# A change to a kernel

A Trainium2 kernel in raw Bass. Each change is traced through the code before it is run; then its result is given, and at the end why.

## The inputs

From the reference program:

~~~python
D_MODEL = 1024
BATCH = 1
SEQ = 1024
DEPTH = 1
CTX_LEN = 256
GRID_W = 64
GDN_HEADS = 4
GDN_DK = 128
GDN_DV = 128
GDN_CONV = 5
GDN_CHUNK = 64
DIFF_HEADS = 4
DIFF_DK = 64
DIFF_DV = 2 * DIFF_DK
Q_BLOCK = 128
ROPE_THETA = 10000.0
D_MIX = GDN_HEADS * GDN_DV + DIFF_HEADS * DIFF_DV
GDN_QK = GDN_HEADS * GDN_DK
GDN_QKV = 2 * GDN_QK + GDN_HEADS * GDN_DV
GDN_Z = GDN_HEADS * GDN_DV
GDN_GATES = 2 * GDN_HEADS
GDN_COLS = GDN_QKV + GDN_Z + 2 * GDN_GATES
DIFF_QK = DIFF_HEADS * 2 * DIFF_DK
DIFF_COLS = 2 * DIFF_QK + DIFF_HEADS * DIFF_DV
IN_COLS = GDN_COLS + DIFF_COLS
MOE_GROUPS = 4
EXPERTS_PER_GROUP = 8
N_EXPERTS = MOE_GROUPS * EXPERTS_PER_GROUP
TOPK_IN_GROUP = 2
D_EXPERT = 512
EXPERT_BLOCK = 128
LN_EPS = 1e-5
NORM_EPS = 1e-6
kernel_name = 'hybrid_gdn_diffattn_hmoe_block'
~~~

The reference program's inputs, by name, type and shape:

~~~text
x: float32 [1, 1024, 1024]
c: float32 [1, 1024]
ctx: float32 [1, 256, 1024]
c_ctx: float32 [1024]
w_ada: float32 [1, 1024, 6144]
b_ada: float32 [1, 6144]
w_in: float32 [1, 1024, 3600]
conv_w: float32 [1, 5, 1536]
gdn_a_log: float32 [1, 2, 4]
gdn_dt_bias: float32 [1, 2, 4]
gdn_norm_w: float32 [1, 128]
diff_lambda: float32 [1, 4, 64]
diff_norm_w: float32 [1, 128]
w_out: float32 [1, 1024, 1024]
ln1_g: float32 [1, 1024]
ln1_b: float32 [1, 1024]
w_router_group: float32 [1, 1024, 4]
b_router_group: float32 [1, 4]
w_router_expert: float32 [1, 1024, 32]
b_router_expert: float32 [1, 32]
w_expert_gate: float32 [1, 32, 1024, 512]
w_expert_up: float32 [1, 32, 1024, 512]
w_expert_down: float32 [1, 32, 512, 1024]
ln2_g: float32 [1, 1024]
ln2_b: float32 [1, 1024]
~~~

## The kernel

This version passes the check below. Parts that the changes do not touch are left out, as marked.

~~~python
import math
from contextlib import ExitStack, contextmanager
import numpy as np
import concourse.bass as bass
from concourse import mybir
F32 = mybir.dt.float32
I32 = mybir.dt.int32
F32R = mybir.dt.float32r
ALU = mybir.AluOpType
ACT = mybir.ActivationFunctionType
AX = mybir.AxisListType.X
P = 128
D = 1024
KD = D // P
SEQ, CTX = 1024, 256
TL, TC = SEQ // P, CTX // P
TT = TL + TC
TOK = SEQ + CTX
# ... lines 19 to 21 left out
NC = 512
CONV = 5
NMOD = 6 * D
NG, NE, EG = 4, 32, 8
DE = 512
SUB = 32
SUBS = P // SUB
QUADS = 2 * SEQ // P + NE // SUBS
BLOCKS = QUADS * SUBS
RANKS = BLOCKS + 4
PLAN_EXPERT, PLAN_QUADS, PLAN_EXPERTS, PLAN_BLOCKS = 0, NE, NE + 1, NE + 2
PLAN = PLAN_BLOCKS + 1
# ... lines 34 to 39 stand in the diff
LN_EPS, NORM_EPS = 1e-5, 1e-6
LAM_INIT = 0.8 - 0.6 * math.exp(0.0)
GDN_GATES_AT = 4 * HD
DIFF_AT = GDN_GATES_AT + 16
TAIL_AT = [DIFF_AT + HD, DIFF_AT, DIFF_AT + 2 * HD, 3 * HD]
BIG = 1.0e30
GATE_KINDS = 5
G_DECAY, G_NEGC, G_EGC, G_ETOT, G_TAIL = range(GATE_KINDS)
LEVELS32 = 5
class Link:
    def __init__(self, eng, sem):
        self.eng, self.sem, self.base, self.n = eng, sem, 0, 0
# ... lines 52 to 66 left out
class Machine:
    def __init__(self, nc, dram):
        self.nc, self.dram = nc, dram
        self.top, self.limit = 16512, 229312
        self.high = 229312 - 4 * (H * TOK + TT * HD + TT * 16)
        self.psum = nc.alloc_psum_tensor("psum", [P, 8 * NC], F32)
        self.keep = {}
    def sb(self, name, shape, dt=F32):
        size = 4 * int(np.prod(shape[1:]))
        t = self.nc.alloc_sbuf_tensor_at(name, shape, dt, offset=self.top)
        self.top += -(-size // 32) * 32
        assert self.top <= self.limit, f"{name} ends at {self.top}"
        return t
    def bank(self, b, n=NC, at=0):
        return self.psum[:, b * NC + at:b * NC + at + n]
    def sem(self, name, lasting=False):
        s = self.nc.alloc_semaphore(name)
        if not lasting:
            self.phase_sems.append(s)
        return s
    def scratch(self, name, shape, dt=F32):
        self.dram[name] = self.nc.dram_tensor(name, shape, dt, kind="Internal").ap()
        return self.dram[name]
def split_product(nc, out, x, w, first, final):
    for n, (a, b) in enumerate(((x[0], w[0]), (x[1], w[0]), (x[0], w[1]))):
        last = nc.tensor.matmul(out, a, b, start=(first and n == 0), stop=(final and n == 2))
    return last
def one(ap, i):
    return ap[bass.ds(i, 1)]
# ... lines 96 to 99 left out
def layer_norm_stats(nc, dve, link, st, mv, src, plain=False):
    for c in range(2):
        last = nc.vector.bn_stats(st[:, c, :], src[:, c * NC:(c + 1) * NC])
    link(last, plain=plain)
# ... lines 104 to 107 left out
class Modulation:
    def __init__(self, m, g, bank, ring, part):
        self.m, self.g, self.bank, self.ring, self.part = m, g, bank, ring, part
        self.loaded = [m.sem(f"ada_loaded{g}_{u}") for u in range(len(ring))]
        self.product, self.kept, self.turned, self.cols_kept = (
            m.sem(f"ada_{n}{g}") for n in ("product", "kept", "turned", "cols_kept"))
        self.w = m.dram["w_ada"].rearrange("(k p) (g n) -> g k p n", p=P, n=GW)
    def load(self, sp, k):
        u, n = k % len(self.ring), k // len(self.ring)
        if n:
            sp.wait_ge(self.product, k - len(self.ring) + 1)
        sp.dma_start(self.ring[u][:, :], self.w[self.g, k]).then_inc(self.loaded[u], 16)
    def multiply(self, pe, k):
        m, u, n = self.m, k % len(self.ring), k // len(self.ring)
        pe.wait_ge(self.loaded[u], 16 * n + 16)
# ... lines 123 to 130 left out
    def turn(self, pe, chunks, banks):
        m = self.m
        pe.wait_ge(self.kept, 1)
        for j in range(4):
            for c in chunks:
                at = 32 * c
                last = m.nc.tensor.matmul(m.bank(banks[c], 2, 2 * j), self.part[at:at + 32, j * P:(j + 1) * P],
                                          m.keep["ident"][at:at + 32, at:at + 2], start=True, stop=True, tile_position=(at, 0))
        last.then_inc(self.turned, 1)
    def keep_columns(self, dve, chunks, banks, first):
        m, modT = self.m, self.m.keep["modT"]
        dve.wait_ge(self.turned, 1)
        for n, c in enumerate(chunks):
            j = first + 4 * n
            last = m.nc.vector.tensor_copy(modT[:, j:j + 4, :], m.bank(banks[c], 8).rearrange("p (j r) -> p j r", r=2))
        last.then_inc(self.cols_kept, 1)
    def scale_columns(self, dve, scale):
        dve.wait_ge(self.cols_kept, 1)
        here = self.m.keep["modT"][:, scale * KD:(scale + 1) * KD, :]
        return self.m.nc.vector.tensor_scalar(here, here, 1.0, None, ALU.add)
def normed_input(m):
    nc, d = m.nc, m.dram
    mask = m.sb("mask", [P, 7, P])
    m.spare = {"masks": (m.top - 4 * 6 * P, m.top)}
    modT = m.sb("modT", [P, 5 * KD, 2])
# ... lines 156 to 158 left out
    m.keep.update(mask=mask, modT=modT, ident=mask[:, 0, :], ones=mask[:, 1, :], tri=[mask[:, 2, :], mask[:, 3, :]],
                  before=mask[:, 4, :], neg=[mask[:, 5, :], mask[:, 6, :]])
    m.keep.update(small=small, eps_ln=small[:, 68:69], eps_norm=small[:, 69:70])
    ident = m.keep["ident"]
    m.scratch("mod_rows", [6, D])
# ... lines 164 to 186 left out
    loaded = [m.sem(f"x_loaded{u}") for u in range(TT)]
# ... lines 188 to 199 left out
    with nc.Block() as block:
        @block.sync
        def _(sp):
            def load(t):
                sp.dma_start(xt[t][:, :], x[t]).then_inc(loaded[t], 16)
            load(0)
            sp.dma_start(craw[:, :, :], d["c_cols"].rearrange("p (k r) -> p k r", r=2)).then_inc(c_loaded, 16)
            sp.dma_start(small[:, :], d["small"]).then_inc(small_loaded, 16)
            load(1)
            sp.dma_start(mask[:, :, :], d["masks"].rearrange("p (s n) -> p s n", n=P)).then_inc(small_loaded, 16)
            for t in range(2, 7):
                load(t)
            for k in range(KD):
                if k < 3:
                    load(7 + k)
                ada.load(sp, k)
# ... lines 216 to 223 left out
        def _(act):
            def deviation(t):
                act.wait_ge(stats, t + 1)
                nc.scalar.activation(sd[t][:, :], mv[t][:, 1:2], ACT.Sqrt, bias=m.keep["eps_ln"]).then_inc(std, 1)
            def norm(t):
                act.wait_ge(shifted, t + 1)
                nc.scalar.activation(xt[t][:, :], xt[t][:, :], ACT.Identity, scale=sd[t][:, :], bias=nb[t][:, :]).then_inc(normed, 1)
# ... lines 231 to 233 left out
            def modulate(k, dst):
                for r, here in STREAMS:
                    last = nc.scalar.activation(dst[:, here], hT[:, k, here], ACT.Identity,
                                                scale=modT[:, KD + k, r:r + 1], bias=modT[:, k, r:r + 1])
# ... lines 238 to 256 left out
        def _(pe):
            def turn(t):
# ... lines 259 to 262 left out
                for k in range(KD):
                    last = nc.tensor.transpose(turned_x(t, k < LOW_K)[:, k % LOW_K, :], xt[t][:, k * P:(k + 1) * P], ident)
# ... lines 265 to 285 left out
        def _(dve):
            link = Link(dve, own)
            def measure(t):
                dve.wait_ge(loaded[t], 16)
# ... lines 290 to 298 left out
            def modulate(k):
                if k >= 2:
                    dve.wait_ge(rested, k - 1)
                for r, here in STREAMS:
                    last = nc.vector.tensor_scalar(h[k % 2][:, here], hT[:, k, here],
                                                   modT[:, KD + k, r:r + 1], modT[:, k, r:r + 1], ALU.mult, ALU.add)
# ... lines 305 to 323 left out
            for k in range(KD):
                if k in BY_ACT:
                    dve.wait_ge(by_act, BY_ACT.index(k) + 1)
                    src = made[k]
                else:
                    modulate(k)
                    src = h[k % 2]
                dve.wait_ge(headed, k + 1)
                nc.vector.tensor_tensor(hT_rest[:, k, :], src[:, :], hT_head[:, k, :], ALU.subtract).then_inc(rested, 1)
# ... lines 333 to 341 left out
def load_head(m, sp, c):
    if c == 0:
        sp.dma_start(m.keep["cw"][:, :], m.dram["conv_cols"]).then_inc(m.keep["cw_loaded"], 16)
    sp.dma_start(m.keep["wm"][c % 2][:, :, :], m.dram["w_in"][:, c * P:(c + 1) * P].rearrange("(k p) n -> p k n", p=P)
                 ).then_inc(m.keep["wm_loaded"][c % 2], 16)
def load_tail(m, sp, g):
    at, loaded = TAIL_AT[g], m.keep["wt_loaded"][g % 2]
    sp.dma_start(m.keep["wt"][g % 2][:, :, 0:NC], m.dram["w_in"][:, at:at + NC].rearrange("(k p) n -> p k n", p=P)).then_inc(loaded, 16)
    if TAIL_AT[g] == DIFF_AT + 2 * HD:
        gates = m.dram["w_in"][:, GDN_GATES_AT:DIFF_AT].rearrange("(k p) n -> p k n", p=P)
        sp.dma_start(m.keep["wt"][g % 2][:, :, NC:], gates).then_inc(loaded, 16)
# ... lines 353 to 355 left out
def delta_inputs(m):
    nc, d, ident, hT_head, hT_rest = (m.nc, m.dram, m.keep["ident"], m.keep["hT_head"], m.keep["hT_rest"])
# ... lines 358 to 378 left out
    raw = [m.sb(f"raw{u}", [P, TT, P]) for u in range(2)]
# ... lines 380 to 392 left out
    QK = 2 * H
# ... lines 394 to 399 left out
    with nc.Block() as block:
# ... lines 401 to 409 left out
        def _(pool):
# ... lines 411 to 414 left out
            for c in range(PARTS):
                u, h = c % 2, c % H
                if c >= H:
                    pool.wait_ge(normed if c < QK else kept, c + 1)
                    src = nrm[u] if c < QK else raw[u]
                    dst = d["k" if c < QK else "v"][:, :, h * P:(h + 1) * P].rearrange("t p n -> p t n")
                    pool.dma_start(dst, src[:, :, :]).then_inc(tok_stored[u], 16)
# ... lines 422 to 428 left out
        def _(pe):
# ... lines 430 to 439 left out
            def turn(c):
                pe.wait_ge(silued, c + 1)
                pe.wait_ge(kept, c)
                for t in range(tiles(c)):
                    at = t * P + (gap if t >= TL else 0)
                    last = nc.tensor.transpose(m.psum[:, 3 * NC + t * P:3 * NC + (t + 1) * P],
                                               act_out[c % 2][:, at:at + P], ident)
                last.then_inc(turned, 1)
            def turn_back(c):
                pe.wait_ge(normed, c + 1)
                for g, t0 in enumerate(range(0, tiles(c), 4)):
# ... lines 451 to 453 left out
                    for t in range(t0, min(t0 + 4, tiles(c))):
                        last = nc.tensor.transpose(m.bank(6 + n % 2, P, (t - t0) * P), nrm[c % 2][:, t, :], ident)
# ... lines 456 to 477 left out
        def _(act):
            for c in range(PARTS + 1):
# ... lines 480 to 485 left out
                if c < PARTS:
# ... lines 487 to 490 left out
                    if c >= H or c < 2:
                        src = m.psum[:, SEQ:TOK] if c >= H else hT_head[:, 0, SEQ:TOK]
                        nc.scalar.activation(padded[u][:, 2 * gap + SEQ:2 * gap + TOK], src, ACT.Copy)
# ... lines 494 to 509 left out
                if c:
# ... lines 511 to 517 left out
                    nc.scalar.activation(raw[u][:, 0:n, :], m.psum[:, 3 * NC:3 * NC + n * P].rearrange("p (t n) -> p t n", n=P),
                                         ACT.Copy).then_inc(kept, 1)
                    if b < QK:
                        act.wait_ge(summed, b + 1)
                        nc.scalar.activation(sd[:, :], ssq[:, :], ACT.Sqrt, bias=m.keep["eps_norm"]).then_inc(rooted, 1)
        @block.vector
        def _(dve):
# ... lines 525 to 534 left out
            for c in range(PARTS):
# ... lines 536 to 555 left out
                if 1 <= c <= QK:
# ... lines 557 to 563 left out
                    link(nc.vector.tensor_tensor(nrm[u][:, 0:n, :], raw[u][:, 0:n, :], raw[u][:, 0:n, :], ALU.mult))
# ... lines 565 to 573 left out
                    nc.vector.tensor_tensor(nrm[u][:, 0:n, :], raw[u][:, 0:n, :], sd[:, 0:n].unsqueeze(2).to_broadcast([P, n, P]),
                                            ALU.mult).then_inc(normed, 1)
    m.top = top
def token_inputs(m):
    nc, d, ident = m.nc, m.dram, m.keep["ident"]
# ... lines 579 to 602 left out
    g_loaded, g_own, folded, softened, gated, sums, rows_kept, rows_stored_, tailed, exped, exped_e, decayed = (
        m.sem("dg_" + n) for n in ("loaded", "own", "folded", "softened", "gated", "sums", "rows_kept", "rows_stored", "tailed", "exped",
                                   "exped_e", "decayed"))
    K, Q, V, Z = range(4)
    PREPARE = 3
    items = [(g, t) for g in range(4) for t in (FIRST_TILES if g == K else range(TT if g == V else TL))]
    ends = [sum(g <= e for g, _ in items) for e in range(4)]
    turning = ends[Q]
    small_loaded = m.sem("d_small_loaded")
    read, roped, turned, turned_kept = (m.sem("d_" + n) for n in ("read", "roped", "turned", "turned_kept"))
    proj, headed, split = (m.keep["d_" + n] for n in ("proj", "headed", "split"))
    kept, stored = m.sem("d_kept"), m.sem("d_stored")
    at = m.high + 4 * H * TOK
    wa = [nc.alloc_sbuf_tensor_at(f"wa_late{u}", [P, GW], F32, offset=at + 4 * GW * u) for u in range(2)]
    parts = [nc.alloc_sbuf_tensor_at("ada_part_late0", [P, PIECE], F32, offset=at + 4 * 2 * GW),
             nc.alloc_sbuf_tensor_at("ada_part_late1", [P, PIECE], F32, offset=at + 4 * (2 * GW + PIECE))]
    ada = [Modulation(m, g + 1, 3, wa, parts[g]) for g in range(2)]
    bias_loaded = [m.sem(f"ada_bias_loaded{g}") for g in range(2)]
    rows_stored, scaled = [m.sem(f"ada_rows_stored{g}") for g in range(2)], m.sem("ada_scaled")
    ADA_ITEMS = [[3, 3, 4, 5, 5, 6, 7, 8], [*range(10, 18)]]
    SHIFTS, SCALES = {2: 7, 3: 4}, {0: 5, 1: 6}
    own = m.sem("d_dve_link")
    stores = [(Q, t) for t in range(TL)] + [(Z, t) for t in range(TL)]
    def gate(k, r):
        return gates[:, :, :].rearrange("p t (k r h) -> p t k r h", k=2, r=2)[:, :, k, r, :]
    def span(g):
        return NC + 16 * (g == V)
    def right_bank(n):
        return m.bank((4, 7)[n % 2], NC + 16 - LEFT)
    def in_turn(before, item, after):
        for n, (g, t) in enumerate(items):
            if n == PREPARE + (ends[g - 1] if g else 0) and g + 1 < 4:
                before(g + 1)
            item(n, g, t)
            if 0 <= n - 2 < turning:
                after(n - 2, *items[n - 2])
    with nc.Block() as block:
        @block.sync
        def _(sp):
            sp.dma_start(rope[:, :, :, :], d["rope"].rearrange("(t p) (f n) -> p t f n", p=P, f=2)).then_inc(small_loaded, 16)
            sp.dma_start(rg[:, :, :, :], d["rep_gates"].rearrange("p (w r h) -> p w r h", w=2, r=2)).then_inc(g_loaded, 16)
            def store(n):
                g, t = stores[n]
                if g == Q:
                    sp.wait_ge(turned_kept, ends[K] + t + 1)
                else:
                    sp.wait_ge(kept, TT + t + 1)
                sp.dma_start(d["dqT" if g == Q else "z"][t], stage[:, :]).then_inc(stored, 16)
            def store_rows(g, chunks, to):
                sp.wait_ge(ada[g].kept, 1)
                for n, c in enumerate(chunks):
                    sp.dma_start(d["mod_rows"][to:to + 1, n * PIECE:(n + 1) * PIECE], parts[g][32 * c:32 * c + 1, :]
                                 ).then_inc(rows_stored[g], 16)
            def load_bias(g):
# ... lines 657 to 662 stand in the diff
                store(n)
            sp.wait_ge(proj, ends[Q])
            load_tail(m, sp, Z)
            sp.wait_ge(roped, turning)
# ... lines 667 to 672 stand in the diff
                for r in range(2):
                    ahead.load_k(sp, r, s)
            sp.dma_start(ahead.compact[:, :, :], d["compact"].rearrange("p (s n) -> p s n", n=P // 4)).then_inc(ahead.compact_loaded, 16)
            for n in range(TL, 2 * TL):
                store(n)
                if n == TL + 4:
                    sp.wait_ge(rows_kept, 1)
                    sp.dma_start(d["gc_rows"].rearrange("r q n -> q r n"), rows[:, :, :]).then_inc(rows_stored_, 16)
                elif n == TL + 5:
                    sp.wait_ge(rows_stored_, 16)
                    for s in range(2):
# ... lines 684 to 690 stand in the diff
            for part in ada:
                for k in range(KD):
                    if part is ada[1] and k < 2:
                        pool.wait_ge(ada[0].product, KD - 1 + k)
                    part.load(pool, k)
            for r in range(2):
                ahead.mask_row(pool, r, 0)
        @block.tensor
        def _(pe):
            def product_in_two(n, x, w, first, final):
                for i, (a, b) in enumerate(((x[0], w[0]), (x[1], w[0]), (x[0], w[1]))):
                    for out, part in ((m.bank(n % 3, LEFT), b[:, 0:LEFT]), (right_bank(n), b[:, LEFT:])):
# ... lines 703 to 741 left out
            def turn(n, g, t):
# ... lines 743 to 745 left out
                for h in range(H):
                    last = nc.tensor.transpose(m.bank(5 + n % 2, P, h * P), rc[:, h * P:(h + 1) * P], ident)
# ... lines 748 to 752 left out
        def _(act):
# ... lines 754 to 765 left out
            def item(n, g, t):
# ... lines 767 to 771 left out
                if g == V and t == 8:
                    act.wait_ge(ada[0].turned, 1)
                    act.wait_ge(rows_stored[0], 32)
                if g == V and t == 9:
                    act.wait_ge(ada[1].turned, 1)
                    act.wait_ge(rows_stored[1], 32)
# ... lines 778 to 789 left out
            def soften():
# ... lines 791 to 795 left out
                nc.scalar.activation(ge[:, :, :, :, :], ge[:, :, :, :, :], ACT.Ln, bias=1.0).then_inc(softened, 1)
# ... lines 797 to 804 left out
            def keep_turned(n, g, t):
                act.wait_ge(turned, n + 1)
                src = m.bank(5 + n % 2)
                if g == K:
                    dst, src = dkT[:, :, t * P:(t + 1) * P], src.rearrange("p (h n) -> p h n", h=H)
                else:
                    free_stage()
                    dst = stage[:, :]
                nc.scalar.activation(dst, src, ACT.Copy).then_inc(turned_kept, 1)
# ... lines 814 to 818 left out
        def _(dve):
# ... lines 820 to 862 left out
            def step_gates():
# ... lines 864 to 867 left out
                for k, dst in ((0, gx[:, B]), (1, gx[:, A])):
                    cp(dst[:, 0, TC:TT, :], gate(k, 0)[:, 0:TL, :])
                    cp(dst[:, 0, 0:TC, :], gate(k, 0)[:, TL:TT, :])
                    for s in range(TT):
                        last = cp(dst[:, 1, s, :], gate(k, 1)[:, TT - 1 - s, :])
# ... lines 873 to 908 left out
class DeltaAhead:
# ... lines 910 to 925 left out
    def load_row(self, sp, r, s):
        row = self.m.dram["gc_rows"][r, s * H:(s + 1) * H, :].rearrange("h n -> (h n)").unsqueeze(0).to_broadcast([P, HD])
        sp.dma_start(self.rowb[r][s % 2][:, :, :].rearrange("p h n -> p (h n)"), row).then_inc(self.row_loaded[r][s % 2], 16)
    def load_k(self, sp, r, s):
        here = slice(self.tile(r, s) * P, (self.tile(r, s) + 1) * P)
        sp.dma_start(self.kT[r][s % 3][:, :, :], self.m.dram["kT"][:, :, here].rearrange("h p n -> p h n")
# ... lines 932 to 936 left out
    def decay(self, act, r, s):
        self.pool_row.wait(act, "RM", r, s)
        for h in range(H):
            last = self.m.nc.scalar.activation(self.dec[r][:, h, :], self.rowb[r][s % 2][:, h, :], ACT.Exp,
                                               bias=self.m.keep["G"][:, r, s, G_DECAY, h:h + 1])
        self.act_front.done(last, "dec", r, s)
def delta_rule(m):
    nc, d = m.nc, m.dram
# ... lines 945 to 1022 left out
    with nc.Block() as block:
        @block.sync
        def _(sp):
# ... lines 1026 to 1029 left out
            def load_kq(r, s):
# ... lines 1031 to 1034 left out
                for src, dst in ((d["kT"], kT), (d["qT"], qT))[:1 + with_out(s)]:
                    sp.dma_start(dst[r][s % 3][:, :, :], src[:, :, here].rearrange("h p n -> p h n")).then_inc(kq_loaded[r][s % 3], 16)
            def load_v(r, s):
                ago(dve_scan, sp, "R", r, s, 2)
                src = d["v"][tile(r, s)].rearrange("p (h n) -> p h n", h=H)
                sp.dma_start(vt[r][s % 2][:, :, :], src).then_inc(v_loaded[r][s % 2], 16)
            def load_k(r, s):
                ago(pe_scan, sp, "KV", r, s, 2)
                src = d["k"][tile(r, s)].rearrange("p (h n) -> p h n", h=H)
                sp.dma_start(kt[r][s % 2][:, :, :], src).then_inc(k_loaded[r][s % 2], 16)
# ... lines 1045 to 1241 left out
        def _(act):
            def copy(dst, src, scale=1.0):
                return nc.scalar.activation(dst, src, ACT.Copy, scale=scale)
# ... lines 1245 to 1302 left out
        def _(dve):
# ... lines 1304 to 1310 left out
            def turned(dst, src):
                return nc.vector.transpose(dst[:, :, :].rearrange("p h n -> p (h n)"), src[:, :, :].rearrange("p h n -> p (h n)"))
# ... lines 1313 to 1435 left out
class HeadOutputs:
    def __init__(self, m):
# ... lines 1438 to 1445 left out
        self.loaded = [m.sem(f"g_loaded{u}", lasting=True) for u in range(2)]
# ... lines 1447 to 1450 left out
    def load(self, sp, t):
        d, u = self.m.dram, t % 2
        if t >= 2:
            sp.wait_ge(self.kept, t - 1)
        for dst, src in ((self.of[u][:, :], d["o"][0, t + TC]), (self.orv[u][:, :], d["o"][1, TT - 1 - t]), (self.z[u][:, :], d["z"][t]),
                         (self.Y[u][:, H:, :].rearrange("p h n -> p (h n)"), d["od"][t])):
            sp.dma_start(dst, src).then_inc(self.loaded[u], 16)
    def first_heads(self, t):
        return self.Y[t % 2][:, 0:H, :].rearrange("p h n -> p (h n)")
    def join(self, dve, t):
        u = t % 2
        dve.wait_ge(self.loaded[u], 64 * (t // 2) + 64)
# ... lines 1463 to 1470 left out
    def root(self, act, t):
        ms = self.ms[t % 2][:, :]
        act.wait_ge(self.summed, t + 1)
        self.m.nc.scalar.activation(ms, ms, ACT.Sqrt, bias=self.m.keep["eps_norm"], scale=1.0 / P).then_inc(self.rooted, 1)
# ... lines 1475 to 1484 left out
    def turn(self, pe, t):
# ... lines 1486 to 1490 left out
        for k in range(KD):
            last = m.nc.tensor.transpose(m.psum[:, k * P:(k + 1) * P], self.Y[t % 2][:, k, :], m.keep["ident"])
        last.then_inc(self.turned, 1)
    def keep(self, act, t):
        act.wait_ge(self.turned, t + 1)
        for g in range(2):
            last = self.m.nc.scalar.activation(self.yT[t % 2][:, g * H:(g + 1) * H, :].rearrange("p k n -> p (k n)"), self.m.bank(g),
                                               ACT.Copy, scale=self.m.keep["nw"][:, g:g + 1])
# ... lines 1499 to 1506 left out
def attention(m):
    nc, d, ident = m.nc, m.dram, m.keep["ident"]
# ... lines 1509 to 1514 left out
    m.after = m.top
# ... lines 1516 to 1524 left out
    SC = float(DK) ** -0.5
# ... lines 1526 to 1556 left out
    with nc.Block() as block:
        @block.sync
        def _(sp):
            sp.dma_start(lamr[:, :, :], d["rep_lambda"].rearrange("p (a n) -> p a n", n=DK)).then_inc(lam_loaded, 16)
            def load(t):
                sp.wait_ge(scored[0], H * (t - 1))
                sp.wait_ge(scored[1], H * (t - 1))
                sp.dma_start(qT[t % 2][:, :, :], d["dqT"][t].rearrange("p (h n) -> p h n", h=H)).then_inc(q_loaded[t % 2], 16)
# ... lines 1565 to 1569 left out
            for dst, src in ((nw[:, :], d["norm_cols"]),
                             (rep_mod[:, :], d["mod_rows"][2:3, :].to_broadcast([P, D])),
                             (w_out[:, :, :], d["w_out"].rearrange("(k p) n -> p k n", p=P))):
                sp.dma_start(dst, src).then_inc(w_loaded, 16)
            for t in range(TL):
                if t + 2 < TL:
                    load(t + 2)
                store(t)
                if 2 <= t < 4:
                    sp.wait_ge(stored[t - 2], 16)
                    outputs.load(sp, t - 2)
# ... lines 1581 to 1589 left out
        def _(pe):
# ... lines 1591 to 1606 left out
            def turn(n, g):
# ... lines 1608 to 1613 left out
                for t in range(t0, t0 + w):
                    last = nc.tensor.transpose(m.bank(6, P, (t - t0) * P), A[n % 2][:, t * P:(t + 1) * P], ident)
# ... lines 1616 to 1646 left out
        def _(act):
            def exp(n, c, a, z, part, done):
                act.wait_ge(maxed[c], n + 1)
                nc.scalar.activation(E[n % 2][c][:, a:z], scores(c, a, z), ACT.Exp, bias=mx[n % 2][c][:, 2:3],
                                     scale=SC, accum_out=rs[n % 2][c][:, part:part + 1]).then_inc(done, 1)
# ... lines 1652 to 1749 left out
def mixed_output(m):
    nc, d, ident, modT = m.nc, m.dram, m.keep["ident"], m.keep["modT"]
    raw = m.keep["raw"] = {"hidden": nc.alloc_sbuf_tensor_at("raw_hidden", [P, SLOTS, 2, KD, DE], F32, offset=COLD)}
# ... lines 1753 to 1779 left out
    with nc.Block() as block:
        @block.sync
        def _(sp):
# ... lines 1783 to 1797 left out
            for t in range(TL):
                if t + 2 < TL:
                    outputs.load(sp, t + 2)
# ... lines 1801 to 1812 left out
        def _(act):
            def deviation(w, t):
                act.wait_ge(stats[w], t + 1)
                nc.scalar.activation(sd[w][t % 2][:, :], mv[w][t % 2][:, 1:2], ACT.Sqrt, bias=m.keep["eps_ln"]).then_inc(std[w], 1)
            def keep_x(t):
# ... lines 1818 to 1820 left out
                for k in range(KD if t < TL - 1 else KD // 2):
                    if t == TL - 2 and k == 3:
                        deviation(0, TL - 1)
                    last = nc.scalar.activation(h2T[t % 2][:, k, :], m.bank(4 + k // 4)[:, k % 4 * P:(k % 4 + 1) * P], ACT.Identity,
                                                scale=modT[:, 4 * KD + k, 0:1], bias=modT[:, 3 * KD + k, 0:1])
                last.then_inc(x_kept, 1)
            def norm_again(t):
# ... lines 1828 to 1832 left out
                nc.scalar.activation(xn[u][:, :], x1[u][:, :], ACT.Identity, scale=sd[1][u][:, :], bias=nb[u][:, :]).then_inc(x_normed, 1)
# ... lines 1834 to 1836 left out
            def gate(t):
# ... lines 1838 to 1840 left out
            gate(2)
            outputs.keep(act, 1)
            for t in range(TL):
# ... lines 1844 to 1850 left out
                gate(t + 3)
# ... lines 1852 to 1856 left out
        def _(dve):
# ... lines 1858 to 1914 left out
            for k in range(KD // 2, KD):
                last = nc.vector.tensor_scalar(h2T[(TL - 1) % 2][:, k, :], m.bank(4 + k // 4)[:, k % 4 * P:(k % 4 + 1) * P],
                                               modT[:, 4 * KD + k, 0:1], modT[:, 3 * KD + k, 0:1], ALU.mult, ALU.add)
            last.then_inc(x_half_kept, 1)
        @block.tensor
        def _(pe):
# ... lines 1921 to 1932 left out
            def turn_x(t):
# ... lines 1934 to 1936 left out
                for k in range(KD):
                    last = nc.tensor.transpose(m.psum[:, 4 * NC + k * P:4 * NC + (k + 1) * P], xn[t % 2][:, k * P:(k + 1) * P], ident)
# ... lines 1939 to 1958 left out
                    turn_x(t - 1)
            route(TL - 2)
            turn_x(TL - 1)
            route(TL - 1)
    m.top, m.limit = m.after, HOT
def slot_of(place):
    return (place + 1) % SLOTS
def expert_loader(m, sp, place, u, copied=None):
    plan, raw, loaded = m.keep["plan"], m.keep["raw"], m.keep["raw_loaded"]
    e = sp.value_load(plan[0:1, bass.ds(place + PLAN_EXPERT, 1)], min_val=0, max_val=NE - 1)
    h = slot_of(u)
# ... lines 1970 to 1980 stand in the diff
        load("down", raw["down"][:, u % 2, :, :], loaded["down"][u % 2])
    return hidden, down
KE = DE // P
LONG = 8
def routing(m, block):
    nc, d, small = m.nc, m.dram, m.keep["small"]
    choice = m.keep["choice"]
    gate = m.keep["gate"] = m.sb("gate", [P, 2, TL])
    row = m.keep["row"] = m.sb("row", [P, 2, TL], I32)
    m.after_rows = m.top
    plan = m.keep["plan"] = m.sb("plan", [P, PLAN], I32)
    ranks = m.keep["ranks"] = m.sb("ranks", [P, RANKS], I32)
    tok = m.keep["tok"] = m.sb("tok", [P, QUADS + 2], I32)
# ... lines 1994 to 1999 stand in the diff
    routed = m.keep["routed"] = m.sem("r_routed")
    raw["down"] = m.sb("raw_down", [P, 2, DE // P, D])
    m.keep["now"] = {"hidden": m.sb("now_hidden", [P, 2, KD, DE]), "down": m.sb("now_down", [P, DE // P, D])}
    top = m.top
    ids, eg = m.keep["ids"], choice.eg
    N = NE
    sums_of = m.sb("r_sums_of", [P, 2, P], F32R)
    v = {n: m.sb("r_" + n, [P, TL]) for n in "gsum e2 den".split()}
    total, x, nblk, some, key, pos, ends, base = (m.sb("r_" + n, [P, NE]) for n in "total x nblk some key pos ends base".split())
    own_col = m.sb("r_own_col", [P, NE])
    key_col, pos_col, nblk_col, used, last_, planf = (m.sb("r_" + n, [P, 1]) for n in "key_col pos_col nblk_col used last planf".split())
# ... lines 2011 to 2021 left out
    part_of, in_part = m.sb("r_part_of", [P, PICKS]), m.sb("r_in_part", [P, PICKS])
    part_hot, row_hot = m.sb("r_part_hot", [P, PICKS, QUADS], F32R), m.sb("r_row_hot", [P, PICKS, P], F32R)
    is_part = m.sb("r_is_part", [P, PICKS, QUADS])
    dve_did, act_did, rounded, counted, chosen, keyed, sorted_, placed_, based = (
        m.sem("r_" + n) for n in "dve act rounded counted chosen keyed sorted placed based".split())
    ordered, order_turned, planned, listed, turned, picked, token_summed, token_ready = (
        m.sem("r_" + n) for n in "ordered order_turned planned listed turned picked token_summed token_ready".split())
    lowered = m.sem("r_lowered")
    EXACT = 12582912.0
    @block.sync
    def _(sp):
# ... lines 2033 to 2038 stand in the diff
                part()
    @block.gpsimd
    def _(pool):
        pool.wait_ge(token_ready, 1)
        for u in range(2):
            pool.indirect_dma_start(out=xg[u][:, :], out_offset=None, in_=d["xn2"],
                                    in_offset=bass.IndirectOffsetOnAxis(ap=tok[:, u:u + 1], axis=0)).then_inc(gathered[u], 16)
    @block.vector
    def _(dve):
        link = Link(dve, dve_did)
        tt, ts, red = nc.vector.tensor_tensor, nc.vector.tensor_scalar, nc.vector.tensor_reduce
        stt, cp = nc.vector.scalar_tensor_tensor, nc.vector.tensor_copy
        number = small[:, COUNT:COUNT + NE]
        identity = m.keep["ident"][:, 0:NE]
        def nearest(dst, src, scale, shift):
            link(ts(x_of(dst), src, scale, shift, ALU.mult, ALU.add))
            link(ts(x_of(dst), x_of(dst), EXACT, None, ALU.add))
            link(ts(dst, x_of(dst), -EXACT, None, ALU.add))
        def x_of(dst):
            return x[:, 0:dst.shape[-1]]
        def column(dst, values):
            link(tt(own_col[:, :], values, identity, ALU.mult))
            link(red(dst, own_col[:, :], AX, ALU.add))
# ... lines 2062 to 2128 left out
        link(ts(planf[:, :], planf[:, :], 1.0 / SUBS, None, ALU.mult))
# ... lines 2130 to 2139 left out
        link(nc.vector.reciprocal(gate[:, 0, :], v["den"][:, :]))
        link(tt(gate[:, 1, :], gate[:, 0, :], v["e2"][:, :], ALU.mult))
# ... lines 2142 to 2153 left out
    def _(pe):
        ones, before = sums_of[:, 0, :], sums_of[:, 1, :]
# ... lines 2156 to 2165 left out
        nc.tensor.matmul(m.psum[0:1, 6 * NC:6 * NC + P], lists[:, 0:1], m.keep["ident"], start=True, stop=True).then_inc(order_turned, 1)
# ... lines 2167 to 2172 left out
        nc.tensor.matmul(m.psum[0:1, 5 * NC:5 * NC + P], lists[:, 1:2], m.keep["ident"], start=True, stop=True).then_inc(turned, 1)
# ... lines 2174 to 2178 left out
def experts(m, block):
    nc, d, ident, modT, plan, ranks, tok = (m.nc, m.dram, *(m.keep[n] for n in ("ident", "modT", "plan", "ranks", "tok")))
    raw, loads = m.keep["raw"], m.keep["raw_loaded"]
# ... lines 2182 to 2184 left out
    rep_ln = m.keep["late_ln"] = nc.alloc_sbuf_tensor_at("j_rep_ln", [P, 2, D], F32, offset=COLD + 4 * D * TL)
    early = m.keep["early"] = m.sem("j_early", lasting=True)
    WIDE = D // SUBS
    U2 = range(2)
    now = m.keep["now"]
    xg, gathered = m.keep["xg"], m.keep["gathered"]
    yo = [m.sb(f"i_y{u}", [P, SUBS, WIDE]) for u in U2]
    assert m.top <= COLD
    m.top, m.limit = m.spare["masks"]
    hs = m.sb("i_silu", [P, P])
    hh = [m.sb(f"i_h{u}", [P, P]) for u in U2]
    hT = [m.sb(f"i_hT{u}", [P, P]) for u in U2]
# ... lines 2197 to 2203 stand in the diff
    all_stored = m.sem("i_all_stored")
    nothing_ready, nothing_stored = m.sem("i_nothing_ready"), m.sem("i_nothing_stored")
    stored = [m.sem(f"i_stored{u}") for u in U2]
    x_turned = [m.sem(f"i_x_turned{u}") for u in U2]
    x_kept = [m.sem(f"i_x_kept{u}") for u in U2]
    silued, mixed, h_turned, y_kept = (m.sem("i_" + n) for n in ("silued", "mixed", "h_turned", "y_kept"))
    ybt = d["yb"].rearrange("(q s p) (j n) -> q j p s n", s=SUBS, p=SUB, j=SUBS)
    ybq = d["yb"].rearrange("(q p) n -> q p n", p=P)
    LOW = 2 * SEQ // P
    X_PARTS = ((0, 3), (3, 6), (6, 8), (8, 8))
    def blocks(eng, start=None, block=None, end=None):
        nb = eng.value_load(plan[0:1, PLAN_BLOCKS:], min_val=LOW * SUBS, max_val=BLOCKS)
# ... lines 2216 to 2218 left out
        with ExitStack() as deeper:
            for q in range(QUADS):
                if q >= LOW:
                    deeper.enter_context(eng.If(nb > q * SUBS))
                run(start, q, q // 2, q % 2)
                with ExitStack() as inner:
                    for s in range(SUBS if block else 0):
                        if q >= LOW and s:
                            inner.enter_context(eng.If(nb > q * SUBS + s))
                        block(q, q // 2, q % 2, s)
                run(end, q, q // 2, q % 2)
        return nb
    def place_of(eng, b):
        return eng.value_load(ranks[0:1, b:b + 1], min_val=0, max_val=NE - 1)
    def third(value):
        return (value * 43) >> 7
    def wait_down_loaded(eng, place):
        eng.wait_ge(loads["down"][0], ((place >> 1) + 1) * 16)
        eng.wait_ge(loads["down"][1], (((place + 1) >> 1) + 1) * 16)
    def down_slot(place, k):
# ... lines 2239 to 2244 stand in the diff
        return ap.rearrange("p w (b j x) -> p j w b x", j=SUBS, x=SUB)[:, j]
    def hidden_bank(s):
        return m.bank(2 + s % 2, 2 * P)
    def down_bank(s):
        return m.bank(5 + s % 2, WIDE)
    @block.sync
    def _(sp):
        sp.wait_ge(routed, 1)
        experts_ = sp.value_load(plan[0:1, PLAN_EXPERTS:PLAN_EXPERTS + 1], min_val=2, max_val=NE)
        nq = sp.value_load(plan[0:1, PLAN_QUADS:PLAN_QUADS + 1], min_val=LOW, max_val=QUADS)
        def follow(place, u):
# ... lines 2256 to 2264 left out
        sp.wait_ge(copied["hidden"], experts_ * KD)
# ... lines 2266 to 2269 left out
        with sp.Fori(0, QUADS - LOW) as j:
            with sp.If(nq < j + LOW + 1):
                sp.dma_start(flat(one(ybq, j + LOW)).rearrange("p (k n) -> p k n", k=KD), nothing[:, :].unsqueeze(1).to_broadcast([P, KD, D // KD])).then_inc(nothing_stored, 16)
# ... lines 2273 to 2277 left out
    def _(pool):
        def gather(q, i, u):
            pool.wait_ge(x_turned[u], i)
            pool.indirect_dma_start(out=xg[u][:, :], out_offset=None, in_=d["xn2"],
                                    in_offset=bass.IndirectOffsetOnAxis(ap=tok[:, q:q + 1], axis=0)).then_inc(gathered[u], 16)
        pool.wait_ge(routed, 1)
        nc.gpsimd.memset(nothing[:, :], 0.0).then_inc(nothing_ready, 1)
        blocks(pool, start=lambda q, i, u: gather(q + 2, i + 1, u))
    @block.tensor
    def _(pe):
        def turn_x(i, u):
# ... lines 2289 to 2295 stand in the diff
            for k in ks:
                for j in range(SUBS):
                    last = nc.tensor.matmul(by_blocks(hidden_bank(s)[j * SUB:(j + 1) * SUB, :]), xm[u][:, k, s * SUB:(s + 1) * SUB],
                                            columns_of(now["hidden"][:, :, k, :], j), start=(k == 0), stop=(k == KD - 1),
                                            tile_position=(0, j * SUB))
                last.then_inc(used["hidden"], 1)
        def down(b, s, place):
            pe.wait_ge(h_turned, b + 1)
            if b >= 1:
                pe.wait_ge(y_kept, b - 1)
            pe.wait_ge(copied["down"], place * KE + KE)
            for k in range(KE):
                for j in range(SUBS):
# ... lines 2309 to 2312 left out
        def body(q, i, u, s):
            b = q * SUBS + s
            here, after = place_of(pe, b), place_of(pe, b + 1)
            v, r = (u, s + 1) if s + 1 < SUBS else (1 - u, 0)
# ... lines 2317 to 2319 left out
            hidden(b + 1, v, r, after, range(KD // 2))
            hidden(b + 1, v, r, after, range(KD // 2, KD))
# ... lines 2322 to 2324 left out
        first = place_of(pe, 0)
        for k in range(KD):
            if k < KD - 1:
                pe.wait_ge(first_kept, k + 1)
            else:
                pe.wait_ge(x_kept[0], 1)
            hidden(0, 0, 0, first, range(k, k + 1))
        blocks(pe, lambda q, i, u: turn_x(i + u, 1 - u), body)
    @block.scalar
    def _(act):
        def shape(i, u, ks):
            if ks[0] == 0:
# ... lines 2337 to 2343 stand in the diff
                last.then_inc(x_kept[u], 1)
        def gate(b, s):
            act.wait_ge(used["hidden"], b * KD + KD)
            act.wait_ge(mixed, b)
            nc.scalar.activation(hs[:, :], hidden_bank(s)[:, 0:P], ACT.Silu).then_inc(silued, 1)
        def copy_down(place, b):
            wait_down_loaded(act, place)
            for k in range(KE):
                act.wait_ge(used["down"], b * KE + k + 1)
                nc.scalar.activation(now["down"][:, k, :], down_slot(place, k), ACT.Copy).then_inc(copied["down"], 1)
        def body(q, i, u, s):
            b = q * SUBS + s
            here, after = place_of(act, b), place_of(act, b + 1)
            if X_PARTS[s][0] < X_PARTS[s][1]:
                shape(i + u, 1 - u, X_PARTS[s])
            gate(b + 1, (s + 1) % SUBS)
            with act.If(here < after):
                copy_down(here + 1, b)
            if q >= LOW or s == SUBS - 1:
                act.wait_ge(y_kept, b + 1)
        def store(q, i, u):
            for j in range(SUBS):
# ... lines 2366 to 2371 stand in the diff
            nc.scalar.activation(now["down"][:, k, :], raw["down"][:, 0, k, :], ACT.Copy).then_inc(copied["down"], 1)
        gate(0, 0)
        nq = (blocks(act, block=body, end=store) + (SUBS - 1)) >> 2
        act.wait_ge(stored[0], ((nq + 1) >> 1) * (16 * SUBS))
        act.wait_ge(stored[1], (nq >> 1) * (16 * SUBS))
        act.sem_inc(all_stored, 1)
    @block.vector
    def _(dve):
        def copy_hidden(at, counts, b):
            for first in range(SLOTS):
                dve.wait_ge(loads["hidden"][slot_of(first)], counts[first])
            loaded = raw["hidden"][:, bass.ds(at, 1), :, :, :].rearrange("p a w k n -> p (a w) k n")
            for k in range(KD):
                dve.wait_ge(used["hidden"], b * KD + k + 1)
                nc.vector.tensor_copy(now["hidden"][:, :, k, :], loaded[:, :, k, :]).then_inc(copied["hidden"], 1)
# ... lines 2387 to 2390 left out
        def keep_y(b, i, u, s):
            dve.wait_ge(used["down"], b * KE + KE)
            if s == 0:
                dve.wait_ge(stored[u], 16 * SUBS * i)
            nc.vector.tensor_tensor(yo[u][:, s, :], down_bank(s), rep_g[:, :], ALU.mult).then_inc(y_kept, 1)
# ... lines 2396 to 2398 left out
            dve.wait_ge(mixed, b + 1)
            if b >= 2:
                dve.wait_ge(used["down"], (b - 1) * KE)
            nc.vector.transpose(hT[s % 2][:, :], hh[s % 2][:, :]).then_inc(h_turned, 1)
        def body(q, i, u, s):
            b = q * SUBS + s
            if q > LOW and s == 0:
                ahead[:] = [place_of(dve, b + 1), look(b + 2)]
            after, (later, at, counts) = ahead
            with dve.If(after < later):
                copy_hidden(at, counts, b + 1)
            ahead[:] = [later, look(b + 3)]
# ... lines 2411 to 2417 stand in the diff
        for k in range(KD):
            nc.vector.tensor_copy(now["hidden"][:, :, k, :], raw["hidden"][:, slot_of(0), :, k, :]).then_inc(copied["hidden"], 1)
        here, (after, at, counts) = place_of(dve, 0), look(1)
        with dve.If(here < after):
            copy_hidden(at, counts, 0)
        ahead = [after, look(2)]
        mix(0, 0)
        blocks(dve, block=body)
    m.top = top
def combine(m):
    nc, d, gate, row, ident = m.nc, m.dram, m.keep["gate"], m.keep["row"], m.keep["ident"]
    x1, rep_ln, early = m.keep["x1"], m.keep["late_ln"], m.keep["early"]
# ... lines 2430 to 2445 left out
    with nc.Block() as block:
# ... lines 2447 to 2487 left out
        def _(dve):
            link = Link(dve, own)
            tt, stt = nc.vector.tensor_tensor, nc.vector.scalar_tensor_tensor
            nc.vector.tensor_scalar(by_alpha[:, :], ident, ALPHA, None, ALU.mult)
            tt(by_gate[:, :, :, :].rearrange("p j t n -> p (j t) n"), ident.unsqueeze(1).to_broadcast([P, 2 * TL, P]),
               gate[:, :, :].rearrange("p j t -> p (j t)").unsqueeze(2).to_broadcast([P, 2 * TL, P]), ALU.mult).then_inc(diagonal, 1)
# ... lines 2494 to 2516 left out
        def _(act):
            def deviation(t):
                act.wait_ge(stats, t + 1)
                nc.scalar.activation(sd[t][:, :], mv[t][:, 1:2], ACT.Sqrt, bias=m.keep["eps_ln"]).then_inc(std, 1)
            def scale(t):
                act.wait_ge(inverted, t + 1)
                act.wait_ge(centred, t + 1)
                nc.scalar.activation(acc[t][:, :], acc[t][:, :], ACT.Identity, scale=sd[t][:, :]).then_inc(scaled, 1)
            for t in range(TL):
                deviation(t)
                if t in BY_POOL:
                    scale(t)
def program(nc, dram):
    m = Machine(nc, dram)
# ... lines 2531 to 2568 left out
def kernel(x, c, ctx, c_ctx, w_ada, b_ada, w_in, conv_w, gdn_a_log, gdn_dt_bias, gdn_norm_w,
# ... lines 2570 to 2594 left out
    dram = {}
    for name, a in arrays.items():
        a = arrays[name] = np.ascontiguousarray(a)
        dram[name] = nc.dram_tensor("in_" + name, a.shape, mybir.dt.from_np(a.dtype), kind="ExternalInput").ap()
    dram["out"] = nc.dram_tensor("out", (SEQ, D), F32, kind="ExternalOutput").ap()
    program(nc, dram)
    r = run(nc, [{"in_" + k: a for k, a in arrays.items()}], core_ids=[0])
    return r.results[0]["out"].reshape(1, SEQ, D)
~~~

## The check

Each version is built for the chip and then run in the instruction-level simulator with its race detector on. The run must end, and the outputs must be finite and agree with the reference within bounds. A version can fail by a data race, a semaphore race, a deadlock, NaN or inf, wrong values, a read of memory that it has not written, or a refusal by the build. The simulator fills memory that was never written with NaN and refuses most reads of bytes that still belong to an earlier tile.

## Change 1, to the kernel above

~~~diff
--- before.py
+++ after.py
@@ -34,6 +34,7 @@
 COUNT = 96
 SMALL = COUNT + P
 SLOTS = 3
+RUN = 2
 HOT = 229312 - 4 * 4 * KD * DE
 COLD = HOT - 4 * 2 * KD * DE
 ALPHA = 2.0 ** 0.25
@@ -657,6 +658,7 @@
                 sp.dma_start(parts[g][:, :], d["b_rows"][:, (g + 1) * PIECE:(g + 2) * PIECE]).then_inc(bias_loaded[g], 16)
             load_bias(0)
             store_rows(0, (0, 1), 2)
+            store_rows(0, (2, 3), 3)
             sp.wait_ge(proj, ends[K])
             load_tail(m, sp, V)
             for n in range(TL - 2):
@@ -667,6 +669,7 @@
             load_bias(1)
             for n in range(TL - 2, TL):
                 store(n)
+            store_rows(1, (0, 1), 4)
             store_rows(1, (2, 3), 5)
             sp.wait_ge(proj, ends[V])
             for s in range(2):
@@ -684,7 +687,7 @@
                         for r in range(2):
                             ahead.load_row(sp, r, s)
             for g in range(2):
-                sp.wait_ge(rows_stored[g], 32)
+                sp.wait_ge(rows_stored[g], 64)
             sp.wait_ge(stored, 16 * 2 * TL)
         @block.gpsimd
         def _(pool):
@@ -1970,11 +1973,14 @@
     def load(n, dst, done):
         src = m.dram[f"w_{n}"].rearrange("e (k p) n -> e p k n", p=P)
         sp.dma_start(dst, one(src, e).rearrange("e p k n -> (e p) k n")).then_inc(done, 16)
+    def load_runs(n, dst, done):
+        src = m.dram[f"w_{n}"].rearrange("e (a p r) n -> e p a (r n)", p=P, r=RUN)
+        sp.dma_start(dst.rearrange("p (a r) n -> p a (r n)", r=RUN), one(src, e).rearrange("e p a n -> (e p) a n")).then_inc(done, 16)
     def hidden():
         if copied and place is not SLOTS - 1:
             sp.wait_ge(copied["hidden"], (place - (SLOTS - 1)) * KD)
-        load("gate", raw["hidden"][:, h, 0, :, :], loaded["hidden"][h])
-        load("up", raw["hidden"][:, h, 1, :, :], loaded["hidden"][h])
+        load_runs("gate", raw["hidden"][:, h, 0, :, :], loaded["hidden"][h])
+        load_runs("up", raw["hidden"][:, h, 1, :, :], loaded["hidden"][h])
     def down():
         if copied:
             sp.wait_ge(copied["down"], (place - 1) * KE)
@@ -1994,6 +2000,7 @@
     raw = m.keep["raw"]
     m.keep["raw_loaded"] = {n: [m.sem(f"w_{n}_loaded{u}", lasting=True) for u in range(k)] for n, k in (("hidden", SLOTS), ("down", 2))}
     rep_g = m.keep["rep_g"] = m.sb("rep_g", [P, D // SUBS])
+    run_mod = m.keep["run_mod"] = m.sb("run_mod", [P, 2, KD])
     xg = m.keep["xg"] = [m.sb(f"i_x{u}", [P, D]) for u in range(2)]
     gathered = m.keep["gathered"] = [m.sem(f"i_gathered{u}", lasting=True) for u in range(2)]
     gate_loaded = m.keep["gate_loaded"] = m.sem("r_gate_loaded")
@@ -2033,6 +2040,9 @@
         for j in range(SUBS):
             here = d["mod_rows"][5:6, j * (D // SUBS):(j + 1) * (D // SUBS)]
             sp.dma_start(rep_g[j * SUB:(j + 1) * SUB, :], here.to_broadcast([SUB, D // SUBS])).then_inc(gate_loaded, 16)
+        for w in range(2):
+            sp.dma_start(run_mod[:, w, :].rearrange("p (a r) -> p a r", r=RUN),
+                         d["mod_rows"][3 + w].rearrange("(a p r) -> p a r", p=P, r=RUN)).then_inc(gate_loaded, 16)
         sp.wait_ge(planned, 1)
         for place in range(2):
             for part in expert_loader(m, sp, place, place):
@@ -2197,7 +2207,7 @@
     nothing = m.sb("i_nothing", [P, D // KD])
     m.top, m.limit = m.spare["choice"]
     xm = [m.sb(f"i_xm{u}", [P, KD, P]) for u in U2]
-    rep_g = m.keep["rep_g"]
+    rep_g, run_mod, mod_ready = m.keep["rep_g"], m.keep["run_mod"], m.sem("i_mod_ready")
     routed, gate_loaded, first_kept = m.keep["routed"], m.keep["gate_loaded"], m.sem("i_first_kept")
     copied = {n: m.sem(f"i_{n}_copied") for n in now}
     used = {n: m.sem(f"i_{n}_used") for n in now}
@@ -2239,6 +2249,8 @@
         return raw["down"][:, bass.ds(place & 1, 1), k, :].rearrange("p a n -> p (a n)")
     def hidden_slot(place):
         return nc.s_assert_within(place + 1 - third(place + 1) * SLOTS, 0, SLOTS - 1)
+    def run_columns(x, k):
+        return x[:, :].rearrange("t (a p r) -> t a r p", p=P, r=RUN)[:, k // RUN, k % RUN, :]
     def by_blocks(ap):
         return ap.rearrange("p (w b x) -> p w b x", w=2, x=SUB)
     def columns_of(ap, j):
@@ -2289,7 +2301,7 @@
             pe.wait_ge(gathered[u], 16 * i + 16)
             pe.wait_ge(x_kept[1 - u], i + u)
             for k in range(KD):
-                last = nc.tensor.transpose(m.bank(k // 4)[:, k % 4 * P:(k % 4 + 1) * P], xg[u][:, k * P:(k + 1) * P], ident)
+                last = nc.tensor.transpose(m.bank(k // 4)[:, k % 4 * P:(k % 4 + 1) * P], run_columns(xg[u], k), ident)
             last.then_inc(x_turned[u], 1)
         def hidden(b, u, s, place, ks):
             pe.wait_ge(copied["hidden"], place * KD + ks[-1] + 1)
@@ -2337,7 +2349,7 @@
                 act.wait_ge(x_turned[u], i + 1)
             for k in range(*ks):
                 last = nc.scalar.activation(xm[u][:, k, :], m.bank(k // 4)[:, k % 4 * P:(k % 4 + 1) * P], ACT.Identity,
-                                            scale=modT[:, 4 * KD + k, 0:1], bias=modT[:, 3 * KD + k, 0:1])
+                                            scale=run_mod[:, 1, k:k + 1], bias=run_mod[:, 0, k:k + 1])
                 if i == 0 and u == 0 and k < KD - 1:
                     last.then_inc(first_kept, 1)
             if ks[1] == KD:
@@ -2366,6 +2378,7 @@
                 act.dma_start(ybt[q, j], yo[u][j * SUB:(j + 1) * SUB, :, :]).then_inc(stored[u], 16)
         act.wait_ge(routed, 1)
         act.sem_inc(loads["down"][1], 16)
+        act.wait_ge(mod_ready, 1)
         shape(0, 0, (0, KD))
         act.wait_ge(loads["down"][0], 16)
         for k in range(KE):
@@ -2411,7 +2424,8 @@
             mix(b + 1, (s + 1) % SUBS)
             keep_y(b, i, u, s)
         dve.wait_ge(routed, 1)
-        dve.wait_ge(gate_loaded, 16 * SUBS)
+        dve.wait_ge(gate_loaded, 16 * (SUBS + 2))
+        nc.vector.tensor_scalar(run_mod[:, 1, :], run_mod[:, 1, :], 1.0, None, ALU.add).then_inc(mod_ready, 1)
         for first in range(1, SLOTS):
             dve.sem_inc(loads["hidden"][slot_of(first)], 32)
         dve.wait_ge(loads["hidden"][slot_of(0)], 32)
~~~

### Trace

1. The hunks in order.
- `RUN = 2` is new.
- `store_rows(0, (2, 3), 3)` is new on sync: two more DMAs out of `parts[0]` into `mod_rows` row 3, on `rows_stored[0]`.
- `store_rows(1, (0, 1), 4)` is new: two more DMAs out of `parts[1]` into row 4, on `rows_stored[1]`.
- The closing sync wait on `rows_stored[g]` goes from 32 to 64.
- `load_runs` replaces `load` for gate and up: same `raw["hidden"]` slots, same semaphores, other DRAM row order.
- `run_mod`, [P, 2, 8] fp32, is allocated in `routing`.
- Two DMAs fill `run_mod` from rows 3 and 4 on `gate_loaded`.
- `mod_ready` is new, and `run_columns` is new.
- `turn_x` transposes `run_columns(xg[u], k)`.
- `shape` takes scale and bias from `run_mod`.
- Scalar waits `mod_ready` 1. Vector waits `gate_loaded` 96, adds 1.0 to `run_mod[:, 1, :]` and increments `mod_ready`.

2. Do the new row stores read the right data? `store_rows` sends `parts[g][32 * c:32 * c + 1, :]`, one piece per chunk c. With four chunks per group and two pieces per row of 1024, PIECE is 512 and a group holds two mod rows. `ada = [Modulation(m, g + 1, ...)]`, so `parts[0]` is group 1: columns 2048 to 4095, that is row 2 (c = 0, 1) and row 3 (c = 2, 3). `parts[1]` is group 2: row 4 (c = 0, 1) and row 5 (c = 2, 3). The targets 3 and 4 match. Partition 32c is stream 0, the one that `modT[..., 0:1]` held through `ident[at:at + 32, at:at + 2]`. `scratch("mod_rows", [6, D])` has the rows. The values agree.

3. Who else waits on `rows_stored`, and does its count still cover all DMAs? The semaphore has 2 x 16 = 32 per group before, and 4 x 16 = 64 after. The closing sync wait was raised to 64. The scalar engine has two more waits, printed and unchanged:
`if g == V and t == 8: act.wait_ge(ada[0].turned, 1); act.wait_ge(rows_stored[0], 32)` and
`if g == V and t == 9: act.wait_ge(ada[1].turned, 1); act.wait_ge(rows_stored[1], 32)`.
Each now passes at half of the group's total.

4. What do those waits protect? The late buffers are placed by hand: `at = m.high + 4 * H * TOK`, `wa_late0` at `at`, `wa_late1` at `at + 4 * GW`, `ada_part_late0` at `at + 8 * GW`, `ada_part_late1` 4 * PIECE bytes later. With GW = 4 * 512 = 2048, the two parts begin at `at + 16384` and `at + 18432`, each 2048 bytes per partition. The region from `m.high` is sized `4 * (H * TOK + TT * HD + TT * 16)`: after the H * TOK words come TT tiles of HD = 512 words, 2048 bytes each. Tile 8 begins at 8 * 2048 = 16384, exactly `parts[0]`; tile 9 at 18432, exactly `parts[1]`. The V items are the ones with t from 0 to 9, and the waits sit at V t = 8 and t = 9. So the waits let the V output of tiles 8 and 9 be written over the parts. The output statement of `item` is in the left-out lines 778 to 789, but the sizes, the tile numbers and the paired `turned` wait (the PE's reads of the same part) all fit that use only.

5. Does anything else order the new DMA reads before those writes? Sync issues, for g = 0: row 2 pieces, row 3 pieces, then `sp.wait_ge(proj, ends[K])` and `load_tail(m, sp, V)`. The V weights are thus requested after all four stores are issued, but issue is not completion. The Trainium skill's DMA page says completion is not FIFO per issuing engine, and that the only ordering a kernel author has is the completion semaphore at its full increment. `ada[0].turned` covers only PE reads. Sync's own wait at 64 comes at the end of its stream, and in the printed lines nothing from it reaches scalar before V t = 8.

6. Trip with numbers, g = 0. DMAs A, B read partitions 0 and 32; C, D read partitions 64 and 96. Total 64. Scalar passes at 32. If counts go in issue order, A and B are covered while C and D are not, and scalar's write of tile 8 covers all 128 partitions, 64 and 96 among them. If counts arrive in any order, any two of four may be the covered ones, and partial increments of four may even sum to 32. Either way this wait does not order all the reads of `parts[0]` before the write of tile 8.

7. g = 1: sync issues `(0, 1), 4` first, then `(2, 3), 5`. The wait at 32 now nominally covers row 4's stores, and row 5's are left open against the write of tile 9. Same finding.

8. Is the weight layout consistent? `"e (a p r) n -> e p a (r n)"` puts row 256a + 2p + r at partition p, slot k = 2a + r. `run_columns` takes column 256(k // 2) + 2p + k % 2: k = 0 gives 0, 2, ..., 254; k = 3 gives 257, 259, ..., 511; k = 7 ends at 1023. The contraction pairs equal rows for all k. The transpose input steps 2 elements inside a row, with partitions in dim 0; legal. The destination `p (a r) n -> p a (r n)` is contiguous, 1024 words per run. The load still adds 16 each for gate and up, 32 per slot as waited.

9. Does `run_mod` match? `"(a p r) -> p a r"` gives `run_mod[p, w, 2a + r]` = row 3 + w at 256a + 2p + r, the same index. w = 0 is shift (formerly 3*KD), w = 1 is scale (formerly 4*KD), with 1.0 added, as `scale_columns` did for `modT`. Its DMA reads DRAM rows after sync waited both groups to 64. `gate_loaded` totals 4 + 2 = 6 DMAs, 96, equal to `16 * (SUBS + 2)`. Vector writes, increments `mod_ready` on that instruction, and scalar waits it before `shape(0, 0, (0, KD))`. This closes. Growth is 64 bytes per partition.

10. Weighing. The expert side agrees in layout, counts and order. The two scalar waits left at 32 of 64 in `token_inputs` come earlier in the program than any of it. The hazard is independent of values. It could be named a semaphore race too, as 32 can be met by differing stores; the memory conflict on the reused part buffer is the harm that follows. The forecast is a data race at V tile 8, then at tile 9.

Verdict before the run: it fails with a data race (chance of passing: 7 in 100).

### Result

The version failed with a semaphore race.

~~~text
SemaphoreRace: Activation (I-3845) waits for semaphore $158 ada_rows_stored0 >= 32, which can be met by SP (I-2353) (incremented it to 16), SP (I-2354) (incremented it to 32) and also by SP (I-2356) (incremented it to 48), SP (I-2357) (incremented it to 64): on hardware the wait may pass after either.
~~~

## Trying a fix

Steps 3 and 6 found this fault: `ada_rows_stored0 >= 32` is the scalar wait at V `t == 8`, and SP's four stores raise that semaphore to 16, 32, 48 and 64. The wait at `t == 9` on `rows_stored[1]` has the same slip. Both must ask for the full 64.

~~~diff
--- before.py
+++ after.py
@@ -775,8 +775,8 @@
                 if g == V and t == 8:
                     act.wait_ge(ada[0].turned, 1)
-                    act.wait_ge(rows_stored[0], 32)
+                    act.wait_ge(rows_stored[0], 64)
                 if g == V and t == 9:
                     act.wait_ge(ada[1].turned, 1)
-                    act.wait_ge(rows_stored[1], 32)
+                    act.wait_ge(rows_stored[1], 64)
                 if g == Z:
                     free_stage()
~~~

Four stores of 16 make 64 for each group, so both scalar waits now cover every read of the part buffers before V tiles 8 and 9. Sync issues all stores of group 1 before `sp.wait_ge(proj, ends[V])`, so the longer waits close no cycle that the shorter ones left open. The remaining risk is a second fault in the expert path or a tight space total, hidden so far; steps 8 and 9 found layouts and counts in agreement. Chance of passing: 85 in 100.

The patched version passed the check.

The run confirms that waits at 64 remove the ambiguous count; no run tested the hunk for `t == 9` alone, and the patched version was not run on a chip. The patch cures the fault and keeps the whole change. "every read of the part buffers" is too wide: 64 covers the stores' reads, while PE's are covered by `ada[g].turned`.

## Why change 1 failed

The deciding rule is how a wait for at least a count is met: an increment that it did not count must not be able to meet it in place of those that it counted, and here it is safe when ordered after the wait, or after the increments that the wait counted. The two added ones are ordered after neither. Before the change 32 was the full count of two stores, so no increment was left over. On a chip, the Trainium skill's DMA page says that DMAs in flight on one semaphore can fill each other's count, so 32 need not mean that the row 2 stores finished. The likely harm is an overwrite of `parts[1]` while it is read; that write is not printed.

The trace in hindsight. Step 3 and the count in step 6 hold and decide the case. Step 10 chose the wrong class: "It could be named a semaphore race too" was set below the memory conflict. The count against four increments is complete in the print and is met before the write it guards, while the writing statement is left out.

Step 4's "exactly `parts[0]`" rests on inferred sizes for `GW` and `PIECE` and on an unseen output line, so it is likely, not shown. The overwrite in steps 5 to 7 rests on the same inference and was not what this check reported; with both waits at 64 the patched version orders all four stores of each group before those tiles in any case. Steps 8 and 9 agree with the patched version, which keeps those lines and passed.

To carry over. When DMAs are added to an existing semaphore, list every wait on it on all engines: a wait left at the old total, now below the new one, that the extra increments can meet in place of those it counts, with nothing ordering them after it or after the ones it counts, is itself a semaphore race. Where the wait guards the reuse of a buffer that the new DMAs also read, it has to ask for the new total, unless another wait for their completion covers those reads.
